# A change to a kernel

A Trainium2 kernel in Tile. Each change is traced through the code before it is run; then its result is given, and at the end why.

## The inputs

From the reference program:

~~~python
D_MODEL = 1024
BATCH = 1
SEQ = 256
DEPTH = 1
CHUNK = 64
Q_BLOCK = 128
EPS = 1e-6
FOX_HEADS = 4
FOX_DIM = 128
GDN_HEADS = 4
GDN_DK = 128
GDN_DV = 128
GDN_CONV = 4
SB_HEADS = 4
SB_DIM = 128
MEM_TOKENS = 256
MEM_HEADS = 4
MEM_DIM = 128
D_FF = 2816
FFN_CONV = 3
N_BRANCH = 3
FOX_W = FOX_HEADS * FOX_DIM
GDN_KW = GDN_HEADS * GDN_DK
GDN_VW = GDN_HEADS * GDN_DV
SB_W = SB_HEADS * SB_DIM
MEM_W = MEM_HEADS * MEM_DIM
IN_SPLITS = (
    FOX_W, FOX_W, FOX_W, FOX_HEADS,
    GDN_KW, GDN_KW, GDN_VW, GDN_HEADS, GDN_HEADS, GDN_VW,
    SB_W, SB_W, SB_W,
    N_BRANCH * D_MODEL,
)
N_IN = sum(IN_SPLITS)
RET_WIDTH = D_MODEL // 2
RET_HEADS = 4
RET_HEAD_DIM = RET_WIDTH // RET_HEADS
CONV_WIDTH = D_MODEL - RET_WIDTH
CONV_GROUPS = 8
CONV_K = 3
MIX_WIDTH = RET_WIDTH + CONV_WIDTH
IN_COLS = 4 * RET_WIDTH + 3 * CONV_WIDTH
CHUNK_2 = 128
ROPE_BASE = 10000.0
N_GROUPS = 8
EXPERTS_PER_GROUP = 8
N_EXPERTS = N_GROUPS * EXPERTS_PER_GROUP
TOP_K = 2
MOE_BLOCK = 128
def setup_inputs(seed=0):
    out = dict(first_inputs(seed))
    for name, value in second_inputs(seed + 1).items():
        if name != "x":
            out[name + "_2"] = value
    return out
def setup_inputs(seed=0):
    import zlib
    import numpy as np
    out = dict(_drawn_inputs(seed))
    spreads = {}
    factors = {'fox_qnorm': 5.192,
     'fox_knorm': 7.632,
     'gdn_onorm': 3.56,
     'gate_bias': 8.0,
     'norm_xq': 8.0,
     'norm_mem': 8.0,
     'mq_norm': 8.0,
     'mk_norm': 8.0,
     'ffn_conv_b': 4.565,
     'ret_gn_w_2': 5.577,
     'norm2_w_2': 3.207,
     'router_g_b_2': 8.0,
     'router_e_b_2': 8.0,
     'final_norm_w_2': 2.845}
    for name, (base, spread) in spreads.items():
        noise = np.random.default_rng([zlib.crc32(name.encode()), seed]).standard_normal(out[name].shape)
        drawn = base * np.exp(spread * noise) if base else spread * noise
        out[name] = __import__('jax').numpy.asarray(drawn.astype(out[name].dtype))
    for name, factor in factors.items():
        out[name] = (out[name] * factor).astype(out[name].dtype)
    return out
~~~

## The kernel

This version passes the check below. Parts that the changes do not touch are left out, as marked.

~~~python
import math
from contextlib import ExitStack
import numpy as np
import concourse.bass as bass
import concourse.tile as tile
from concourse import mybir
from concourse._compat import with_exitstack
F32 = mybir.dt.float32
F32R = mybir.dt.float32r
I32 = mybir.dt.int32
BF16 = mybir.dt.bfloat16
AF = mybir.ActivationFunctionType
ALU = mybir.AluOpType
AX = mybir.AxisListType
NEG = -1.0e30
EPS = 1e-6
P = 128
T = 256
D = 1024
NE = 64
CAP = 32
# ... lines 22 to 45 left out
    c1 = {}
# ... lines 47 to 128 left out
        self.fin, self.fin_t = {}, {}
# ... lines 130 to 182 left out
        self.fin[name] = self.fin.get(name, 0) + 1
        self.fin_t[name] = max(self.fin_t.get(name, 0.0), self.cur.ready if self.cur else 0.0)
    def wait(self, name, n=1):
# ... lines 186 to 194 left out
        self.tiles, self.per = tiles, per
# ... lines 196 to 208 left out
def kernel_body(ctx: ExitStack, tc: tile.TileContext, I: dict, out: bass.AP):
    nc = tc.nc
    sc = _Sched()
    ACT, DVE, POOL = _Engine(sc, "ACT", nc.scalar), _Engine(sc, "DVE", nc.vector), _Engine(sc, "POOL", nc.gpsimd)
    PE, SP = nc.tensor, nc.sync
    spawn, run, drain, done, wait, banks, STALL = sc.spawn, sc.run, sc.drain, sc.done, sc.wait, sc.banks, sc.STALL
    keep = ctx.enter_context(tc.tile_pool(name="keep", bufs=1))
    psum = ctx.enter_context(tc.tile_pool(name="psum", bufs=1, space=bass.MemoryType.PSUM))
    ctx.enter_context(tc.manual_schedule())
    def bank(tag, counted=True):
        if counted:
            sc.live[tag] += 1
            assert sc.live[tag] <= sc.cap[tag], tag
        return psum.tile([P, 512], F32, name="pb" + tag, tag=tag, bufs=sc.cap[tag])
# ... lines 223 to 226 left out
    def mm(o, l, r, start, stop):
        PE.matmul(o, l, r, start=start, stop=stop, skip_group_check=True)
        n = 1
        for d in r.shape[1:]:
            n *= d
        if r.dtype == F32R:
            sc.charge("PE", 0.00042 * n + 0.008 if n >= 256 else 0.21)
        else:
            sc.charge("PE", max(0.1, 0.00167 * n + 0.01))
    def tr(o, i, idt):
        PE.transpose(o, i, idt)
        sc.charge("PE", 0.11)
# ... lines 239 to 242 left out
    one = keep.tile([P, 1], F32, name="one")
    DVE.memset(one, 1.0)
    dmy = keep.tile([P, 1], F32, name="dmy")
    def table(f):
        ACT.activation(dmy, one, f)
    def copy(o, i, **k):
        ACT.activation(o, i, AF.Copy, **k)
# ... lines 250 to 271 left out
    ident, ones = c3("ident"), c3("ones")
# ... lines 273 to 275 left out
    eps = keep.tile([P, 1], F32, name="eps")
# ... lines 277 to 280 left out
    def warm(n):
        pb = bank("mm", False)
        for _ in range(n):
            nc.tensor.matmul(pb, wk, wk[:, None, :].to_broadcast([P, 4, P]), start=True, stop=True, skip_group_check=True)
# ... lines 285 to 296 left out
    def add_ring(tile, n, at=0):
# ... lines 298 to 315 left out
        ap, a, b, mode = specs[n // 2]
# ... lines 317 to 350 left out
    def convert(m):
        last = 2 * len(specs) - 1
# ... lines 353 to 406 left out
    small = ctx.enter_context(tc.tile_pool(name="small", bufs=1, side="right"))
# ... lines 408 to 422 left out
        return ap1.tile(shape, dt, name=name, tag=tag, bufs=sc.cap[tag])
    def s4(shape, name, dt=F32):
        return slot("s4", shape, name, dt)
    def s2(shape, name, dt=F32):
# ... lines 427 to 434 left out
            sq = small.tile([P, 256], F32, name="sqj", tag="sqj", bufs=2)
# ... lines 436 to 438 left out
        pb = bank("fg")
# ... lines 440 to 462 left out
        DVE.tensor_scalar(a, src, scale, EPS, op0=ALU.mult, op1=ALU.add)
        E = POOL
        DVE.tensor_scalar(q.bitcast(I32), a.bitcast(I32), 1, None, op0=ALU.arith_shift_right)
# ... lines 466 to 474 left out
        DVE.tensor_scalar(q, src, scale, EPS, op0=ALU.mult, op1=ALU.add)
        DVE.tensor_scalar(a, src, -0.5 * scale, -0.5 * EPS, op0=ALU.mult, op1=ALU.add)
        DVE.tensor_scalar(y.bitcast(I32), q.bitcast(I32), 1, None, op0=ALU.arith_shift_right)
# ... lines 478 to 482 left out
    def rsqrt_cols(t, dst, src, scale, cols):
        def each(f):
            for c in cols:
                f(*(v[:, c:c + 1] for v in (t[:, 0], t[:, 1], t[:, 2], dst, src)))
        each(lambda a, y, q, d, s: DVE.tensor_scalar(q, s, scale, EPS, op0=ALU.mult, op1=ALU.add))
        each(lambda a, y, q, d, s: DVE.tensor_scalar(a, s, -0.5 * scale, -0.5 * EPS, op0=ALU.mult, op1=ALU.add))
        each(lambda a, y, q, d, s: DVE.tensor_scalar(y.bitcast(I32), q.bitcast(I32), 1, None, op0=ALU.arith_shift_right))
        each(lambda a, y, q, d, s: DVE.tensor_scalar(y.bitcast(I32), y.bitcast(I32), -1.0, float(0x5f3759df),
                                                     op0=ALU.mult, op1=ALU.add))
        for r in range(3):
            each(lambda a, y, q, d, s: DVE.scalar_tensor_tensor(q, y, y, a, op0=ALU.mult, op1=ALU.mult))
            each(lambda a, y, q, d, s: DVE.scalar_tensor_tensor(d if r == 2 else y, q, 1.5, y, op0=ALU.add, op1=ALU.mult))
    def rsqrt_steps(dst, src, scale, n, near=False):
# ... lines 496 to 499 left out
    def rstd_steps(stt, name):
        ss, rstd, rstdB = stt
        s = small.tile([P, 2], F32, name="ssum", tag="ssum", bufs=2)
        DVE.tensor_reduce(s, ss, axis=AX.X, op=ALU.add)
# ... lines 504 to 515 left out
    def new_stats(nm, wide=True):
# ... lines 517 to 520 left out
        return ss, rstd, small.tile([P, T], F32, name="rstdB" + nm, tag="rstdB", bufs=2)
    def b2(rb_, n=2):
        return rb_[:, None, :].to_broadcast([P, n, T])
    def fm_piece(o, W, X, K, c0=0):
# ... lines 525 to 545 left out
        pb = bank("mm")
# ... lines 547 to 568 left out
        pb = bank("mm")
# ... lines 570 to 594 left out
    rstd, rstdB = st0[1], st0[2]
# ... lines 596 to 620 left out
        pb = bank("fg")
        yield from norm_sums([x for x, _, _ in items], pb)
# ... lines 623 to 641 left out
        DVE.tensor_scalar(pvc(n, 0, w), pvc(n, 0, w), 0.5, None, op0=ALU.mult)
# ... lines 643 to 645 left out
    def post_fm(name, c, pb):
# ... lines 647 to 667 left out
        elif name in ("gq", "gk", "gv"):
# ... lines 669 to 689 left out
            DVE.scalar_tensor_tensor(dst, dst, 1.0, y, op0=ALU.add, op1=ALU.mult)
            free("s2")
        elif name == "gt":
# ... lines 693 to 695 left out
            DVE.tensor_mul(g[:, cg:cg + 2], src, b2(rstdB))
            free("mm")
            yield
            for d in range(2):
                ACT.activation(g[:, cg + d], g[:, cg + d], AF.Tanh, scale=0.5, bias=pvc("gate_bias", b * 8 + 2 * cc + d))
        yield
        done(name)
    def post_tm(name, c, pb):
# ... lines 704 to 706 left out
        for i in range(2):
            copy(dst[:, i, c * 256:(c + 1) * 256], pb[:, i * T:(i + 1) * T], scale=rstd[:, i:i + 1])
# ... lines 709 to 711 left out
    def smalls():
        yield from banks(1)
        pb = bank("fg")
# ... lines 715 to 720 left out
        DVE.tensor_mul(smT[0:12], pb[0:12, 0:T], rstdB[0:12])
        yield
        for i in range(2):
            tr(pb[:, T + i * 16:T + i * 16 + 12], smT[0:12, i * P:(i + 1) * P], ident[0:12, 0:12])
# ... lines 725 to 735 left out
        def rbb(n):
            return rb[:, None, RB[n]:RB[n] + 4].to_broadcast([P, 2, 4])
# ... lines 738 to 742 left out
        ACT.activation(e, e, AF.Exp, scale=-1.0)
        ACT.activation(ea, rb[:, RB["gdn_a_log"]:RB["gdn_a_log"] + 4], AF.Exp)
        ACT.activation(bt, sm[:, :, 4:8], AF.Exp, scale=-1.0)
        ACT.activation(e, e, AF.Ln, bias=1.0)
        table(AF.Exp)
        yield
        DVE.tensor_scalar(bt, bt, 1.0, None, op0=ALU.add)
        DVE.reciprocal(bt, bt)
        DVE.scalar_tensor_tensor(lf, y[:, :, 0:8], 0.0, e, op0=ALU.max, op1=ALU.add)
        DVE.tensor_scalar(lf[:, :, 0:4], lf[:, :, 0:4], -1.0, None, op0=ALU.mult)
        DVE.scalar_tensor_tensor(lf[:, :, 4:8], lf[:, :, 4:8], -1.0, ea[:, None, :].to_broadcast([P, 2, 4]),
# ... lines 754 to 757 left out
    def blocks(o, l, r, q0, q1):
        for q in range(q0, q1):
            for a in range(2):
                s = slice(a * 64, a * 64 + 64)
                mm(o[s, q * 64:(q + 1) * 64], l[s, q], r[s, q] if len(r.shape) == 3 else r[s], True, True)
    def gdn():
# ... lines 764 to 770 left out
        DVE.tensor_mul(rG, c1("triL")[:, None, :].to_broadcast([P, 8, 64]), g8[:, :, None].to_broadcast([P, 8, 64]))
# ... lines 772 to 786 left out
        DVE.tensor_sub(nd, r2(pg, 8), gcs[:, 0:8, None].to_broadcast([P, 8, 64]))
        free("fg", "fg")
        dT, dC = g2("dT"), nd
        DVE.tensor_add(dT, nd, c1("dmT")[:, None, :].to_broadcast([P, 8, 64]))
        DVE.tensor_sub(dC, c1("dm")[:, None, :].to_broadcast([P, 8, 64]), nd)
# ... lines 792 to 801 left out
        DVE.tensor_mul(dC, dC, be8[:, :, None].to_broadcast([P, 8, 64]))
# ... lines 803 to 807 left out
        for r, p in ((ck, pk), (cq, pq)):
            for i in range(2):
                for h in range(4):
                    for a in range(2):
                        s = slice(i * P + a * 64, i * P + a * 64 + 64)
                        c = slice((i * 4 + h) * 64, (i * 4 + h + 1) * 64)
# ... lines 814 to 819 left out
        eyeb = c1("eye")[:, None, :].to_broadcast([P, 8, 64])
        L1 = g2("Lm")
        DVE.tensor_mul(L1, L, c1("M1")[:, None, :].to_broadcast([P, 8, 64]))
# ... lines 823 to 827 left out
        def lm(b):
            m = g2("Lm")
            POOL.tensor_mul(m, L, c1("M%d" % b)[:, None, :].to_broadcast([P, 8, 64]))
# ... lines 831 to 834 left out
        pb = bank("fg")
# ... lines 836 to 838 left out
        copy(rs(U), pb)
        free("fg")
        yield
        for b in (2, 4, 8, 16, 32):
# ... lines 843 to 851 left out
            copy(V[:, 4:8], r2(pb, 8)[:, 4:8])
# ... lines 853 to 879 left out
        for i in range(2):
            for h in range(4):
                for a in range(2):
                    s = slice(a * 64, a * 64 + 64)
# ... lines 884 to 886 left out
        for a in range(2):
            copy(wT[:, a].rearrange("p a b -> p (a b)"), pw[a])
        free("fg", "fg")
        yield
        for i in range(2):
            yield from banks(1)
            pb = bank("fg")
            for h in range(4):
                for a in range(2):
                    s = slice(a * 64, a * 64 + 64)
                    mm(pb[s, h * P:(h + 1) * P], U[s, i * 4 + h], vb[s, i, h * P:(h + 1) * P], True, True)
            yield
            copy(u[:, i], pb)
# ... lines 900 to 904 left out
        for n in range(4):
            i, a = divmod(n, 2)
            s = slice(a * 64, a * 64 + 64)
# ... lines 908 to 937 left out
            if n < 3:
                Sn = g2("St").rearrange("p a b -> p (a b)").rearrange("p (a b) -> p a b", a=4)
                if n:
                    DVE.tensor_mul(Sn, Sp, et[:, 16 + n * 4:20 + n * 4, None].to_broadcast([P, 4, P]))
# ... lines 942 to 950 left out
    def gdn_qg():
# ... lines 952 to 958 left out
        for i in range(2):
            yield from banks(2, "s2")
            rQ = s2([P, 4, P], "rQ")
            DVE.tensor_mul(rQ, c1("triB")[:, None, :].to_broadcast([P, 4, P]),
                           glog[:, i, 4:8, None].to_broadcast([P, 4, P]))
# ... lines 964 to 977 left out
        for i in range(2):
            for what in "kv":
# ... lines 980 to 982 left out
                for h in range(4):
                    tr(pb[:, h * P:(h + 1) * P], src[:, h, i * P:(i + 1) * P], ident)
                yield
                for d, w in ((kbg, "be"), (ktl, "et")) if what == "k" else ((vb, "beta"),):
                    DVE.tensor_mul(r2(d[:, i], 4), r2(pb, 4), sm[w][:, i * 4:i * 4 + 4, None].to_broadcast([P, 4, P]))
# ... lines 988 to 995 left out
    def gdn_out(i, po):
        yield from banks(1, "s2")
        sq = s2([P, 4, P], "osq")
        ACT.activation(rs(sq), po, AF.Square)
        yield
        r = smallA.tile([P, 2, 4], F32, name="orr", tag="orr", bufs=3)
        DVE.tensor_reduce(r[:, 0], sq, axis=AX.X, op=ALU.add)
        yield from rsqrt_steps(r[:, 1], r[:, 0], 1.0 / 128, 4)
        on = sq
        DVE.tensor_mul(on, r2(po, 4), r[:, 1, :, None].to_broadcast([P, 4, P]))
# ... lines 1006 to 1008 left out
        pb = bank("fg")
        for h in range(4):
            tr(pb[:, h * P:(h + 1) * P], on[:, h], ident)
# ... lines 1012 to 1020 left out
        if sc.fin.get("yb", 0) == 1:
# ... lines 1022 to 1024 left out
    def softmax_tail(Sb, hs, nk, vt, y, qs, scale=None, vwait=None):
# ... lines 1026 to 1028 left out
        for pb, hh in Sb:
            n = len(hh)
            DVE.tensor_reduce(mx[:, hh[0]:hh[0] + n], r2(pb[:, :n * N], n), axis=AX.X, op=ALU.max, negate=True)
        if scale is not None:
            yield from scale[1]
            for h in hs:
                DVE.tensor_mul(mx[:, h:h + 1], mx[:, h:h + 1], scale[0](h))
        yield
        Pb = []
        for pb, hh in Sb:
            yield from banks(1, "s2")
            pt = s2([P, len(hh), N], "pexp")
            for q, h in enumerate(hh):
                ACT.activation(pt[:, q], pb[:, q * N:(q + 1) * N], AF.Exp, bias=mx[:, h:h + 1],
                    scale=1.0 if scale is None else scale[0](h), accum_out=sm[:, h:h + 1])
# ... lines 1044 to 1046 left out
        DVE.reciprocal(sm[:, hs[0]:hs[0] + len(hs)], sm[:, hs[0]:hs[0] + len(hs)])
        for pt, hh in Pb:
            DVE.tensor_mul(pt, pt, sm[:, hh[0]:hh[0] + len(hh), None].to_broadcast([P, len(hh), N]))
# ... lines 1050 to 1053 left out
        per = 512 // (n * P)
        for k0 in range(0, nk, per):
# ... lines 1056 to 1058 left out
            for kt in range(k0, k0 + m):
                for pt, hh in Pb:
                    for q, h in enumerate(hh):
                        o = (kt - k0) * n + hs.index(h)
                        tr(pb[:, o * P:(o + 1) * P], pt[:, q, kt * P:(kt + 1) * P], ident)
# ... lines 1064 to 1068 left out
            if k0 == 0:
                copy(rs(t), pb[:, :m * n * P])
# ... lines 1071 to 1094 left out
    def fox(i):
        lf, fq, fk = t_["logf"], t_["fq"], t_["fk"]
        N = (i + 1) * P
        per = 512 // N
# ... lines 1099 to 1101 left out
        for pb, hh in Sb:
            for q, h in enumerate(hh):
# ... lines 1104 to 1106 left out
                mm(o, lf[:, 0, h:h + 1].to_broadcast([P, P]), cst1[:, oT:oT + N], False, False)
                if i == 1:
                    mm(o[:, P:], lf[:, 1, h:h + 1].to_broadcast([P, P]), c1("ntri"), False, False)
                mm(o[:, i * P:], identr, mfoxr, False, True)
                yield
        yield from softmax_tail(Sb, [0, 1, 2, 3], i + 1, lambda: t_["fv"], "ya", slice(i * P, (i + 1) * P),
# ... lines 1113 to 1120 left out
    def stick():
# ... lines 1122 to 1139 left out
        for b in range(3):
            e = s2([P, 512], "se")
            ACT.activation(e, zb[b], AF.Abs)
            ACT.activation(e, e, AF.Exp, scale=-1.0)
            sp.append(e)
            yield
        for b in range(3):
            ACT.activation(sp[b], sp[b], AF.Ln, bias=1.0)
        table(AF.Exp)
        yield
        for b in range(3):
            DVE.scalar_tensor_tensor(sp[b], zb[b], 0.0, sp[b], op0=ALU.max, op1=ALU.add)
# ... lines 1152 to 1185 left out
    def bg_a1():
        for n, (name, c, mode) in enumerate(order):
# ... lines 1188 to 1190 left out
            if n == 5:
                copy(identr, c1("ident"))
                copy(mfoxr, c1("mfox"))
                copy(msbr, c1("msb"))
# ... lines 1195 to 1210 left out
    def post_mix(b, n, ct, pb):
        g = t_["gates"][b * 2 + ct // 4][:, ct % 4:ct % 4 + 2]
        m = mixed[ct // 4][:, ct % 4:ct % 4 + 2]
        if n == 0:
            DVE.scalar_tensor_tensor(m, g, 1.0, r2(pb), op0=ALU.add, op1=ALU.mult)
# ... lines 1216 to 1218 left out
        t = s2([P, 2, T], "mt")
        DVE.scalar_tensor_tensor(t, g, 1.0, r2(pb), op0=ALU.add, op1=ALU.mult)
# ... lines 1221 to 1229 left out
        for d in range(2):
            k = ct + d
            copy(mixT[0][:, k], m[:, d], scale=0.5)
# ... lines 1233 to 1272 left out
    def mem_prep():
        yield
        yield from banks(6, "s4")
        mem.extend(s4([P, D], "memt") for i in range(2))
        memX.parts.extend(_Cat([s4([P, 4, T], "mX%d%d" % (q, r), F32R) for r in range(2)], 4) for q in range(2))
        for i in range(2):
            nc.gpsimd.dma_start(mem[i], I["mem"][0, i * P:(i + 1) * P, :])
# ... lines 1280 to 1320 left out
    def post_mv(c, pb):
        for i in range(2):
            copy(mv[:, i, c * 256:(c + 1) * 256], pb[:, i * T:(i + 1) * T], scale=stm[1][:, i:i + 1])
# ... lines 1324 to 1327 left out
    def mq_norm(c):
# ... lines 1329 to 1331 left out
        sq, pb = s4([P, 2, T], "nsq"), bank("fg")
        ACT.activation(rs(sq), rs(mq[:, 2 * c:2 * c + 2]), AF.Square)
# ... lines 1334 to 1354 left out
    def cross_tail(c, i, pb):
        hs = [2 * c, 2 * c + 1]
        yield from softmax_tail([(pb, hs)], hs, 2, lambda: mv, ym, slice(i * P, (i + 1) * P),
                                scale=(lambda h: rq[c][:, 2 * (h % 2) + i:2 * (h % 2) + i + 1], wait("rq%d" % c)), vwait=("mv%d" % c, 1))
        yield
        done("ym%d" % c)
        if sc.fin.get("ym0", 0) == 2:
            ym.ready = 4 if sc.fin.get("ym1", 0) == 2 else 2
# ... lines 1363 to 1378 left out
    def bg_mo():
# ... lines 1380 to 1392 left out
        table(AF.Silu)
        yield from banks(1, "mm")
        pb = bank("mm")
# ... lines 1396 to 1409 left out
    def post_up(f, pbs):
        yield from wait("rstd2")
        ap2 = pools["ap2"]
        ys = []
# ... lines 1414 to 1421 left out
        for w in range(2):
            y = ap2.tile([P, 2, T], F32, name="fy", tag="fy", bufs=4)
            ct = w * 22 + 2 * f
            for d in range(2):
                ACT.activation(y[:, d], pads[w][:, d, 2:], AF.Identity, scale=pvc("ffn_conv", 88 + ct + d),
                               bias=pvc("ffn_conv_b", ct + d))
            ys.append(y)
            yield
            for j in (1, 0):
                for d in range(2):
                    DVE.scalar_tensor_tensor(y[:, d], pads[w][:, d, j:j + T], pvc("ffn_conv", j * 44 + ct + d), y[:, d],
                                             op0=ALU.mult, op1=ALU.add)
            yield
        ACT.activation(ys[0], ys[0], AF.Silu)
        yield
        DVE.tensor_mul(ys[0], ys[0], ys[1])
# ... lines 1438 to 1440 left out
        yield from split(gh, gl, ys[0])
# ... lines 1442 to 1445 left out
    def down_part(f, kk, hf, W):
        gh, gl = gx[f]
        c = slice(hf * 512, hf * 512 + 512)
        for i in range(2):
            s = slice(i * P, (i + 1) * P)
            mm3(accs[2 * i + hf], (gh[:, kk, s], gl[:, kk, s]), (W[0][:, 0, c], W[1][:, 0, c]), f == 0 and kk == 0,
                f == NF - 1 and kk == 1)
    def ffn_end(hf):
        c = slice(hf * 512, hf * 512 + 512)
        for i in range(2):
            DVE.tensor_add(xres[:, i, c], xres[:, i, c], accs[2 * i + hf])
            free("fg")
        for q in range(2):
            spawn(xt_steps(xres, 2 * hf + q, X3[0], "norm1_w_2", st3[0]))
    X3 = [None]
    st3 = new_stats("n1")
    def bg_ffn():
        to_ffn()
        for f in range(NF + 2):
# ... lines 1465 to 1487 left out
            if f > 1:
# ... lines 1489 to 1494 left out
                if f < NF + 1:
                    for kk in range(2):
                        W = get_piece()
                        for hf in range(2):
                            down_part(f - 2, kk, hf, W)
                            yield
                else:
                    W = [get_piece(), get_piece(1)]
                    for hf in range(2):
                        for kk in range(2):
                            down_part(f - 2, kk, hf, W[kk])
                            yield
                        ffn_end(hf)
# ... lines 1508 to 1512 left out
    def to_m2():
# ... lines 1514 to 1521 left out
        pools["cst2"] = ap3r.tile([P, C2V.shape[1]], F32, name="cst2")
        nc.gpsimd.dma_start(pools["cst2"], I["cst2"])
# ... lines 1524 to 1535 left out
    def w2(shape, name):
        return pools["ap3"].tile(shape, F32, name=name, tag="r2", bufs=6)
# ... lines 1538 to 1546 left out
    def post_m2(name, c, pb):
        src = r2(pb)
        yield from wait("tables")
        if name in ("q", "k"):
# ... lines 1551 to 1553 left out
            for o in (0, 64):
                i = 64 - o
                DVE.scalar_tensor_tensor(t[o:o + 64], src[i:i + 64], s,
                                         rt["sr"][i:i + 64, None, :].to_broadcast([64, 2, T]), op0=ALU.mult, op1=ALU.mult)
# ... lines 1558 to 1560 left out
        elif name in ("v", "g"):
            for i in range(2):
                ACT.activation(rt[name][:, i, c * 256:(c + 1) * 256], src[:, i], AF.Silu if name == "g" else AF.Copy,
                    scale=rstd3[:, i:i + 1])
# ... lines 1565 to 1569 left out
        elif name == "u":
# ... lines 1571 to 1577 left out
            for d in range(2):
                copy(y[:, d], pad[:, d, 2:], scale=pvc("conv_w_2", 8 + 2 * c + d))
            yield
            for j in (1, 0):
                for d in range(2):
                    DVE.scalar_tensor_tensor(y[:, d], pad[:, d, j:j + T], pvc("conv_w_2", j * 4 + 2 * c + d), y[:, d],
                                             op0=ALU.mult, op1=ALU.add)
# ... lines 1585 to 1598 left out
    def retention():
# ... lines 1600 to 1604 left out
        for h in range(4):
            tr(pk[:, h * P:(h + 1) * P], k[:, h, 0:P], ident)
# ... lines 1607 to 1611 left out
        for h in range(4):
            copy(kdt[:, h], pk[:, h * P:(h + 1) * P], scale=c2("kd")[:, h:h + 1])
# ... lines 1614 to 1631 left out
        copy(rs(stt), pk)
        free("fg")
        yield
        for n in range(2):
            yield from banks(1)
            po = bank("fg")
            for h in range(4):
                c = slice(h * P, (h + 1) * P)
# ... lines 1640 to 1644 left out
    def ret_out(n, po):
        o3 = r2(po, 4)
        m = smallA.tile([P, 3, 4], F32, name="gnm", tag="gnm", bufs=2)
        DVE.tensor_reduce(m[:, 0], o3, axis=AX.X, op=ALU.add)
        DVE.tensor_scalar(m[:, 0], m[:, 0], 1.0 / 128, None, op0=ALU.mult)
        oc = w2([P, 4, P], "oc")
        DVE.tensor_sub(oc, o3, m[:, 0, :, None].to_broadcast([P, 4, P]))
# ... lines 1652 to 1654 left out
        ACT.activation(rs(sq), rs(oc), AF.Square)
        yield
        DVE.tensor_reduce(m[:, 1], sq, axis=AX.X, op=ALU.add)
        yield from rsqrt_steps(m[:, 2], m[:, 1], 1.0 / 128, 4, True)
        yield from wait("m_g", 2)
        DVE.tensor_mul(oc, oc, m[:, 2, :, None].to_broadcast([P, 4, P]))
        DVE.tensor_mul(rs(oc), rs(oc), rt["g"][:, n])
        done("rg")
        if sc.fin["rg"] == 2:
# ... lines 1664 to 1668 left out
        pb = bank("fg")
        for h in range(4):
            tr(pb[:, h * P:(h + 1) * P], oc[:, h], ident)
        yield
        y = sq
        DVE.tensor_mul(y, r2(pb, 4), pv[:, PV["ret_gn_w_2"]:PV["ret_gn_w_2"] + 4, None].to_broadcast([P, 4, P]))
# ... lines 1675 to 1679 left out
        if sc.fin["ret"] == 2:
# ... lines 1681 to 1699 left out
    class X4T:
        def __getitem__(self, idx):
            k = idx[1]
            if k not in x4:
                x4[k] = small.tile([P, T], F32, name="x4T", tag="rstdB", bufs=2)
# ... lines 1705 to 1711 left out
    nc.gpsimd.dma_start(wrt, I["wrt"].rearrange("(k p) n -> p k n", p=P))
# ... lines 1713 to 1716 left out
    def post_o2(c, pb):
        s = slice(c * 256, (c + 1) * 256)
# ... lines 1719 to 1728 left out
        for k in (2 * c, 2 * c + 1):
            for i in range(2):
                mm(plg[0][:, i * 72:(i + 1) * 72], x4[k][:, i * P:(i + 1) * P], wrt[:, k], sc.fin.get("lg", 0) == 0, False)
# ... lines 1732 to 1737 left out
    wg, wu, wd = I["w_gate_2"][0], I["w_up_2"][0], I["w_down_2"][0]
    LAST = (0, 512, 768, D)
# ... lines 1740 to 1742 left out
    for e in range(NE + 1):
        seq += [(e, r) for r in range(4) if e < NE] + [(e - 1, r) for r in (4, 5, 6)[:3 if e == NE else 2] if e > 0]
    first, seq = seq[:NR], seq[NR:]
    assert seq[0][1] == 0 or seq[0][1] > 3
    seq = [k for k in seq if k[1] not in (2, 3) or k[0] == NE - 1]
    wide, narrow, loaded = [], [], []
    def load(slot, key, n=1):
# ... lines 1750 to 1753 left out
        elif e == NE - 1:
            c0, c1 = LAST[r - 4:r - 2]
            src = wd[e, :, c0:c1].rearrange("(k p) n -> p k n", p=P)
            t = slot.view([P, 4, c1 - c0])
        else:
            src = wd[e, (r - 4) * 256:(r - 3) * 256, :].rearrange("(p k) n -> p k n", p=P)
            t = slot.view([P, 2, D])
        SP.dma_start(t, src)
# ... lines 1762 to 1770 left out
    def late(shape):
        for rg in (narrow, wide):
            for x in rg:
                if not any(k in chunks for k in x.keys) and not (seq and x is rg[0]):
                    rg.remove(x)
                    return x.view(shape)
        raise RuntimeError("no slot")
    def load_chunks():
        while seq:
            rg, n = (wide, 2) if seq[0][1] < 4 else (narrow, 1)
            if seq[0][1] > 3 and seq[0][0] == NE - 1 and any(k in chunks for k in rg[0].keys):
# ... lines 1782 to 1786 left out
            if seq[0][1] < 4 and seq[0][0] == NE - 1:
# ... lines 1788 to 1794 left out
    warm(11)
# ... lines 1796 to 1801 left out
    mp = ctx.enter_context(tc.tile_pool(name="mp", bufs=1))
    mb = ctx.enter_context(tc.tile_pool(name="mb", bufs=1, side="right"))
    mqs = ExitStack()
    mq = mqs.enter_context(tc.tile_pool(name="mq", bufs=1, side="right"))
# ... lines 1806 to 1808 left out
    rsd = mp.tile([P, 2], F32, name="rsd")
    s_ = mq.tile([P, 2], F32, name="s4s")
    DVE.tensor_reduce(s_, st4[0], axis=AX.X, op=ALU.add)
    rsqrt_cols(mq.tile([P, 3, 2], F32, name="rsdt"), rsd, s_, 1.0 / D, (0, 1))
    pb = plg[0]
    def mt(shape, name, pool=mq):
        return pool.tile(shape, F32, name="r_" + name)
    lg = mt([P, 2, 72], "lg")
    for i in range(2):
        DVE.scalar_tensor_tensor(lg[:, i], pb[:, i * 72:(i + 1) * 72], rsd[:, i:i + 1],
                                 rb[:, RB["router_g_b_2"]:RB["router_g_b_2"] + 72], op0=ALU.mult, op1=ALU.add)
    free("fg")
    for i in range(2):
        copy(xp[:, i], xres[:, i].rearrange("q (p k) -> q k p", k=8), scale=rsd[:, i:i + 1])
    table(AF.Exp)
    Y = [bank("fg", False) for q in range(4)]
    for i in range(2):
        for hf in range(2):
            mm(Y[2 * i + hf], ident, xres[:, i, hf * 512:(hf + 1) * 512], True, False)
    warm(12)
# ... lines 1829 to 1832 left out
    def bc8(t):
        return t[:, :, None].to_broadcast(s8)
    prio = c3("prio")
    def first_max(dst, v, name):
        m, q, pm = mt([P, 2], name + "m"), mt(s8, name + "q"), mt([P, 2], name + "p")
        DVE.tensor_reduce(m, v, axis=AX.X, op=ALU.max)
        for i in range(2):
            DVE.scalar_tensor_tensor(q[:, i], v[:, i], m[:, i:i + 1], prio, op0=ALU.is_equal, op1=ALU.mult)
        DVE.tensor_reduce(pm, q, axis=AX.X, op=ALU.max)
        DVE.tensor_tensor(dst, q, bc8(pm), op=ALU.is_equal)
        return m
    gsel = mt(s8, "gsel", mp)
    gm = first_max(gsel, lg[:, :, 0:8], "g")
    em, el = mt([P, 2, 8, 8], "em"), mt(s8, "el")
    DVE.tensor_mul(em, lg[:, :, 8:72].rearrange("p i (g e) -> p i g e", g=8),
                   gsel[:, :, :, None].to_broadcast([P, 2, 8, 8]))
    DVE.tensor_reduce(el, em.rearrange("p i g e -> p i e g"), axis=AX.X, op=ALU.add)
    o1, o2, el2 = mt(s8, "o1"), mt(s8, "o2"), mt(s8, "el2")
    m1 = first_max(o1, el, "t1")
    DVE.scalar_tensor_tensor(el2, o1, -3.0e38, el, op0=ALU.mult, op1=ALU.add)
    first_max(o2, el2, "t2")
    m8 = mt(s8, "m8", mp)
    DVE.tensor_add(m8, o1, o2)
    M = mq.tile([P, 2, 8, 8], BF16, name="M")
    DVE.tensor_mul(M, gsel[:, :, :, None].to_broadcast([P, 2, 8, 8]), m8[:, :, None, :].to_broadcast([P, 2, 8, 8]))
# ... lines 1858 to 1864 left out
    gp, ep, gz, ez = mt(s8, "gp", mp), mt(s8, "ep", mp), mt([P, 2], "gz", mp), mt([P, 2], "ez", mp)
# ... lines 1866 to 1869 left out
    table(AF.Silu)
    R1 = mt([P, 2, 64], "R1", mp)
    DVE.scalar_tensor_tensor(R1, pr[:, 0:128].rearrange("p (i e) -> p i e", i=2), 1.0, M64, op0=ALU.add, op1=ALU.mult)
# ... lines 1873 to 1882 left out
    wide += [regroup(t, r, 2) for t, n in ((rA, 4), (big["B"], 6), (big["C"], 2), (rX, 2), (rE, 2)) for r in range(0, n, 2)]
    narrow += [regroup(t, r, 1) for t, r in ((big["C"], 2), (rD, 0), (rE, 2), (rE, 3), (rR, 0), (rF, 0))]
    lap = {k: n for n, k in enumerate(loaded)}
    for rg in (wide, narrow):
        rg.sort(key=lambda x: max(lap[k] for k in x.keys))
    def gates():
        DVE.tensor_reduce(gz, gp, axis=AX.X, op=ALU.add)
        DVE.tensor_reduce(ez, ep, axis=AX.X, op=ALU.add)
        DVE.reciprocal(gz, gz)
        DVE.reciprocal(ez, ez)
        DVE.tensor_mul(ep, ep, bc8(ez))
        g8, den = mt(s8, "g8", mp), mt([P, 2], "den", mp)
        DVE.tensor_mul(g8, ep, m8)
        DVE.tensor_reduce(den, g8, axis=AX.X, op=ALU.add)
        DVE.reciprocal(den, den)
        DVE.tensor_mul(den, den, gz)
        DVE.tensor_mul(g8, g8, bc8(den))
        DVE.tensor_mul(G.rearrange("p i (g e) -> p i g e", g=8), gsel[:, :, :, None].to_broadcast([P, 2, 8, 8]),
                       g8[:, :, None, :].to_broadcast([P, 2, 8, 8]))
        DVE.scalar_tensor_tensor(Gov, R1, CAP + 0.5, G, op0=ALU.is_gt, op1=ALU.mult)
        DVE.tensor_reduce(cm, pr[:, 128:192], axis=AX.X, op=ALU.max)
        DVE.tensor_scalar(nov, cm, CAP + 0.5, float(NE), op0=ALU.is_gt, op1=ALU.mult)
    G, Gov, cm = mt([P, 2, 64], "G", mp), mt([P, 2, 64], "Gov", mp), mt([P, 1], "cm", mp)
    nov = mp.tile([P, 1], I32, name="nov")
    io = c3("io")
    xg = {}
    def onehot(dst, q4):
        DVE.tensor_tensor(dst, io.rearrange("p (e s) -> p e s", e=4)[:, None].to_broadcast([P, 2, 4, CAP]),
                          R1[:, :, q4 * 4:q4 * 4 + 4, None].to_broadcast([P, 2, 4, CAP]), op=ALU.is_equal)
    def gather(q4):
        oh = mb.tile([P, 2, 4, CAP], F32, name="oh", tag="oh", bufs=1)
        onehot(oh, q4)
        xt = xg[q4] = mb.tile([P, 8, P], F32, name="xt", tag="xt", bufs=1)
        for kh in range(2):
            pb = bank("mm", False)
            for k in range(4):
                for i in range(2):
                    mm(pb[:, k * P:(k + 1) * P], xp[:, i, kh * 4 + k], oh[:, i].rearrange("p e s -> p (e s)"),
                       i == 0, i == 1)
            DVE.tensor_mul(xt[:, kh * 4:kh * 4 + 4], r2(pb, 4),
                           pvc("norm2p", kh * 4, 4)[:, :, None].to_broadcast([P, 4, P]))
            yield
    def weights_of(q4):
        S4 = small.tile([P, 2, 4, CAP], F32, name="S4", tag="rstdB", bufs=2)
        onehot(S4, q4)
        DVE.tensor_mul(S4, S4, G[:, :, q4 * 4:q4 * 4 + 4, None].to_broadcast([P, 2, 4, CAP]))
        pb = bank("mm", False)
        for i in range(2):
            tr(pb[:, i * P:(i + 1) * P], S4[:, i].rearrange("p e s -> p (e s)"), ident)
# ... lines 1932 to 1937 stand in the diff
        tT, ab, wt_ = late([P, 8, T]), late([P, 16, P]).rearrange("p (a b) n -> p a b n", a=2), late([P, 2, D])
        a, b, w = ab[:, 0], ab[:, 1], wt_[:, 0]
        with tc.For_i(0, n) as ei:
            gc = small.tile([P, 2, 1], F32, name="ov_g", tag="ssum", bufs=2)
            DVE.tensor_copy(gc, Gov[:, :, bass.ds(ei, 1)])
            for k in range(8):
                pb = bank("mm", False)
                for i in range(2):
                    mm(pb[:, i * P:(i + 1) * P], xp[:, i, k], ident, True, True)
                DVE.tensor_scalar(tT[:, k], pb[:, 0:T], pvc("norm2p", k), None, op0=ALU.mult)
            for f in range(4):
                c = slice(f * P, (f + 1) * P)
                SP.dma_start(a, wg[bass.ds(ei, 1)].rearrange("o (p k) n -> p (o k) n", p=P)[:, :, c])
                SP.dma_start(b, wu[bass.ds(ei, 1)].rearrange("o (p k) n -> p (o k) n", p=P)[:, :, c])
                SP.dma_start(w, wd[bass.ds(ei, 1), c, :].rearrange("o p n -> p (o n)"))
                pb = bank("mm", False)
                for x, wt in enumerate((a, b)):
                    for k in range(8):
                        mm(pb[:, x * T:(x + 1) * T], wt[:, k], tT[:, k], k == 0, k == 7)
                hh = mb.tile([P, T], F32, name="ov_h", tag="hh", bufs=1)
                ACT.activation(hh, pb[:, 0:T], AF.Silu)
                DVE.tensor_mul(hh, hh, pb[:, T:])
                for i in range(2):
                    for hf in range(2):
                        po = bank("mm", False)
                        mm(po, hh[:, i * P:(i + 1) * P], w[:, hf * 512:(hf + 1) * 512], True, True)
# ... lines 1964 to 1969 stand in the diff
        gu = bank("mm", False)
        es = slice((e % 4) * CAP, (e % 4 + 1) * CAP)
        for k in range(8):
            for q in range(4):
                w = ck_[(k // 4) * 2 + q // 2]
                mm(gu[q * 32:(q + 1) * 32, 0:256], xt[:, k, es], w[:, k % 4, (q % 2) * 256:(q % 2) * 256 + 256],
                   k == 0, k == 7)
            if e >= NE - 1 and k % 2:
                warm(1)
        h = mb.tile([P, 256], F32, name="hh", tag="hh", bufs=1)
        ACT.activation(h[64:], gu[0:64, 0:256], AF.Silu)
        DVE.tensor_mul(h[64:], h[64:], gu[64:, 0:256])
        return h
    def turn(h, e):
        hc = h[64:].rearrange("q (c p) -> q c p" if e == NE - 1 else "q (p c) -> q c p", c=2)
        pt = bank("fg", False)
        for c in range(2):
            tr(pt[:, c * 64:(c + 1) * 64], hc[:, c], ident[64:, 64:])
        gT = mb.tile([P, 2, 64], F32, name="gT", tag="gT", bufs=1)
        DVE.tensor_copy(rs(gT), pt[:, 0:P])
        return gT
    def down(e, gT):
        dn = bank("mm", False)
        for hf in range(2):
            w = chunks.pop((e, 4 + hf))
            for c in range(2):
                for q in range(4):
                    mm(dn[q * 32:(q + 1) * 32, 0:256], gT[:, c, hf * 32:(hf + 1) * 32],
                       w[:, c, q * 256:(q + 1) * 256], hf == 0 and c == 0, hf == 1 and c == 1)
        if e % 4 == 0:
            ys[e // 4] = mb.tile([P, D], F32, name="ye", tag="ye", bufs=1)
        out_rows(e, dn, 0, 256)
    def out_rows(e, dn, c0, w):
# ... lines 2003 to 2011 stand in the diff
            w = chunks.pop((e, 4 + r))
            for c in range(4):
# ... lines 2014 to 2043 stand in the diff
    ys, gT = {}, None
    for e in range(NE):
        load_chunks()
        h = gate_up(e)
        nxt = gather(e // 4 + 1) if e % 4 == 3 and e < NE - 1 else iter(())
        next(nxt, None)
        if 0 < e < NE - 1:
            down(e - 1, gT)
        next(nxt, None)
        if e >= NE - 1:
            warm(3)
        gT, g0 = turn(h, e), gT
# ... lines 2056 to 2086 stand in the diff
    arrays = {"pv": np.concatenate([pvv, a["norm2_w_2"].reshape(128, 8)], 1),
              "rb": np.concatenate([a[n].reshape(1, -1) for n, _ in RB_ITEMS], 1),
              "wsm": np.ascontiguousarray(np.concatenate([a["w_in"][0][:, O_FF:O_FF + 4], a["w_in"][0][:, O_GB:O_GB + 4],
                                                          a["w_in"][0][:, O_GA:O_GA + 4]], 1)),
              "wrt": np.ascontiguousarray(np.concatenate([a["router_g_w_2"][0],
                                                          a["router_e_w_2"][0].transpose(1, 0, 2).reshape(D, 64)], 1)),
              "cst1": C1V, "cst2": C2V, "cst3": C3V}
    for n in ("x", "mem", "w_in", "w_oa", "w_ob", "w_oc", "w_out", "w_mq", "w_mkv", "w_mo", "w_up", "w_down", "w_in_2",
              "w_o_2", "w_gate_2", "w_up_2", "w_down_2"):
        arrays[n] = a[n]
    arrays["fnw"] = a["final_norm_w_2"].reshape(1, D)
    return arrays
def kernel(**inputs):
    import concourse.bacc as _bacc
    import concourse.tile as _tile
    from concourse.bass_utils import run_bass_kernel_spmd as _run
    nc = _bacc.Bacc("TRN2", target_bir_lowering=False, num_devices=1)
    arrays = prepare(inputs)
    aps = {n: nc.dram_tensor(f"in_{n}_dram", v.shape, mybir.dt.from_np(v.dtype), kind="ExternalInput").ap()
           for n, v in arrays.items()}
    o = nc.dram_tensor("out_0_dram", (1, T, D), F32, kind="ExternalOutput").ap()
    with _tile.TileContext(nc) as tc:
        kernel_body(tc, aps, o)
    r = _run(nc, [{f"in_{n}_dram": v for n, v in arrays.items()}], core_ids=[0])
    return r.results[0]["out_0_dram"]
~~~

## The check

Each version is built for the chip and then run in the instruction-level simulator with its race detector on. The run must end, and the outputs must be finite and agree with the reference within bounds. A version can fail by a data race, a semaphore race, a deadlock, NaN or inf, wrong values, a read of memory that it has not written, or a refusal by the build. The simulator fills memory that was never written with NaN and refuses most reads of bytes that still belong to an earlier tile. Tile gives a tile its slot at its first write; tiles of one tag take their slots in the order in which the code first writes them, while other ready work may be reordered; a deadlock over slots is found when the kernel is built. The race detector takes semaphore waits and drains, with what follows from them, as order. Queue order serves between TensorE's matmuls and transposes, except in the row-tile case below; on another engine it does not order a compute instruction's write after an earlier compute instruction's read, whatever the distance. It also counts as data races, when nothing orders them, two engines on one PSUM bank and 32-partition quadrant, reads included; two matmuls from different row tiles of one tiling mode into one bank and quadrant; and two Pool instructions in which different Q7 cores both read or both write the same 16 partitions, the cores being counted from each operand's start partition. A wait on an engine's compute instruction covers its earlier compute instructions. Most reads of SBUF or PSUM bytes last written under another tensor's name are refused, padding included.

## Change 1, to the kernel above

~~~diff
--- before.py
+++ after.py
@@ -1932,6 +1932,18 @@
         S = small.tile([P, T], F32, name="Se", tag="sqj", bufs=2)
         ACT.copy(S, pb[:, :T])
         return S
+    def weights_last():
+        S4 = small.tile([P, 2, 4, CAP], F32, name="S4", tag="rstdB", bufs=2)
+        shape = [P, 2, 4, CAP]
+        DVE.tensor_tensor(S4, io.rearrange("p (e s) -> p e s", e=4)[:, None].to_broadcast(shape),
+                          R1[:, :, NE - 1:, None].to_broadcast(shape), op=ALU.is_equal)
+        DVE.tensor_mul(S4, S4, G[:, :, NE - 1:, None].to_broadcast(shape))
+        pb = bank("mm", False)
+        for i in range(2):
+            tr(pb[:, i * P:(i + 1) * P], S4[:, i].rearrange("p e s -> p (e s)"), ident)
+        S = small.tile([P, T], F32, name="Sl", tag="sqj", bufs=2)
+        ACT.copy(S, pb[:, :T])
+        return S
     def overflow():
         n = nc.values_load(nov[0:1, 0:1], min_val=0, max_val=NE,
                            skip_runtime_bounds_check_because="it is 0 or the number of experts")
@@ -1964,6 +1976,37 @@
                         t = wt_[:, 1, hf * 512:(hf + 1) * 512]
                         DVE.tensor_scalar(t, po, gc[:, i], None, op0=ALU.mult)
                         DVE.tensor_add(Y[2 * i + hf], Y[2 * i + hf], t)
+            sums_of(0)
+            sums_of(1)
+            roots()
+    fs, fr, ft = mt([P, 2, 2], "fs", mp), mt([P, 2, 2], "fr", mp), mt([P, 3, 2], "ft", mp)
+    last = {}
+    def sums_of(hf):
+        fin, xout = last["fin"], last["xout"]
+        s = slice(hf * 512, (hf + 1) * 512)
+        for i in range(2):
+            ACT.activation(fin[:, 1, s], Y[2 * i + hf], AF.Square, accum_out=fs[:, i, hf:hf + 1])
+            if not hf:
+                DVE.tensor_mul(xout[:, i, s], Y[2 * i], fin[:, 0, s])
+    def roots():
+        DVE.tensor_reduce(fr[:, 0], fs, axis=AX.X, op=ALU.add)
+        ACT.activation(ft[:, 0], fr[:, 0], AF.Sqrt, scale=1.0 / D, bias=eps)
+        DVE.tensor_scalar(ft[:, 1], fr[:, 0], -0.5 / D, -0.5 * EPS, op0=ALU.mult, op1=ALU.add)
+        DVE.reciprocal(ft[:, 0], ft[:, 0])
+        y, a, q, r = ([t[:, i:i + 1] for i in range(2)] for t in (ft[:, 0], ft[:, 1], ft[:, 2], fr[:, 1]))
+        for i in range(2):
+            DVE.scalar_tensor_tensor(q[i], y[i], y[i], a[i], op0=ALU.mult, op1=ALU.mult)
+        for i in range(2):
+            DVE.scalar_tensor_tensor(r[i], q[i], 1.5, y[i], op0=ALU.add, op1=ALU.mult)
+    def write_out():
+        fin, xout = last["fin"], last["xout"]
+        for i in range(2):
+            r = fr[:, 1, i:i + 1]
+            rows_ = slice(i * P, (i + 1) * P)
+            copy(xout[:, i, 0:512], xout[:, i, 0:512], scale=r)
+            DVE.scalar_tensor_tensor(xout[:, i, 512:], Y[2 * i + 1], r, fin[:, 0, 512:], op0=ALU.mult, op1=ALU.mult)
+            (SP, nc.scalar)[i].dma_start(out[0, rows_, 0:512], xout[:, i, 0:512])
+            SP.dma_start(out[0, rows_, 512:], xout[:, i, 512:])
     def gate_up(e):
         xt = xg[e // 4]
         ck_ = [chunks.pop((e, r)) for r in range(4)]
@@ -2003,9 +2046,11 @@
         y = ys[e // 4][(e % 4) * CAP:(e % 4 + 1) * CAP]
         for q in range(4):
             (DVE.tensor_copy if q % 2 or w < 256 else ACT.copy)(y[:, c0 + q * w:c0 + (q + 1) * w], dn[q * 32:(q + 1) * 32, 0:w])
-    def last_down(gT, S):
+    def last_down(gT, S, S1):
         e = NE - 1
         dn = [bank("mm", False) for r in range(3)]
+        yl = mb.tile([P, T], F32, name="yl", tag="oh", bufs=1)
+        o = [c // 4 for c in LAST]
         def mms(r):
             c0, c1 = LAST[r:r + 2]
             n = (c1 - c0) // 4
@@ -2014,30 +2059,36 @@
                 for q in range(4):
                     mm(dn[r][q * 32:(q + 1) * 32, 0:n], gT[:, c % 2, c // 2 * 32:(c // 2 + 1) * 32],
                        w[:, c, q * n:(q + 1) * n], c == 0, c == 3)
-        def rows(r):
-            c0, c1 = LAST[r:r + 2]
-            out_rows(e, dn[r], c0, (c1 - c0) // 4)
+            DVE.tensor_copy(yl[:, o[r]:o[r + 1]], dn[r][:, 0:n])
         def share(r):
+            n = o[r + 1] - o[r]
             for i in range(2):
-                combine_one(e // 4, S, i, *LAST[r:r + 2])
-        warm(4)
+                for q in range(4):
+                    c = LAST[r] + q * n
+                    b = slice(q * 32, (q + 1) * 32)
+                    mm(Y[2 * i + c // 512][:, c % 512:c % 512 + n], S1[b, i * P:(i + 1) * P], yl[b, o[r]:o[r + 1]], False,
+                       r != 1 and q == 3)
+        for i in range(2):
+            for hf in range(2):
+                c = slice(hf * 512, hf * 512 + 512)
+                mm(Y[2 * i + hf], S[0:96, i * P:(i + 1) * P], ys[e // 4][0:96, c], False, False)
+        table(AF.Sqrt)
         mms(0)
         mms(1)
-        rows(0)
-        rows(1)
         share(0)
         mms(2)
-        rows(2)
+        sums_of(0)
         share(1)
         share(2)
+        sums_of(1)
+        roots()
         overflow()
-    def combine_one(q4, S, i, c0, c1):
-        mm(Y[2 * i + c0 // 512][:, c0 % 512:c0 % 512 + c1 - c0], S[:, i * P:(i + 1) * P], ys[q4][:, c0:c1], False,
-           q4 == NE // 4 - 1)
+        write_out()
     def combine(q4, S):
         for i in range(2):
             for hf in range(2):
-                combine_one(q4, S, i, hf * 512, hf * 512 + 512)
+                c = slice(hf * 512, hf * 512 + 512)
+                mm(Y[2 * i + hf], S[:, i * P:(i + 1) * P], ys[q4][:, c], False, False)
     for _ in gather(0):
         pass
     gates()
@@ -2056,31 +2107,17 @@
         if e % 4 == 1:
             S = weights_of(e // 4)
         if e == NE - 2:
-            fin = late([P, 2, D])
-            nc.gpsimd.dma_start(fin[:, 0], I["fnw"].to_broadcast([P, D]))
+            last["fin"] = late([P, 2, D])
+            nc.gpsimd.dma_start(last["fin"][:, 0], I["fnw"].to_broadcast([P, D]))
+            S1 = weights_last()
         if e == NE - 1:
-            xout = late([P, 2, D])
+            last["xout"] = late([P, 2, D])
             down(e - 1, g0)
-            last_down(gT, Sq)
+            last_down(gT, Sq, S1)
         if e % 4 == 0 and e > 0:
             combine(e // 4 - 1, Sq)
         if e % 4 == 2:
             Sq = S
-    fs, fr, ft = mt([P, 2, 2], "fs", mp), mt([P, 2, 2], "fr", mp), mt([P, 3, 2], "ft", mp)
-    halves = [(i, hf, slice(hf * 512, (hf + 1) * 512)) for i in range(2) for hf in range(2)]
-    for i, hf, s in halves:
-        ACT.activation(fin[:, 1, s], Y[2 * i + hf], AF.Square, accum_out=fs[:, i, hf:hf + 1])
-        if not hf:
-            DVE.tensor_mul(xout[:, i, s], Y[2 * i + hf], fin[:, 0, s])
-    DVE.tensor_reduce(fr[:, 0], fs, axis=AX.X, op=ALU.add)
-    rsqrt_cols(ft, fr[:, 1], fr[:, 0], 1.0 / D, (0, 1))
-    for i, hf, s in halves:
-        r = fr[:, 1, i:i + 1]
-        if hf:
-            DVE.scalar_tensor_tensor(xout[:, i, s], Y[2 * i + hf], r, fin[:, 0, s], op0=ALU.mult, op1=ALU.mult)
-        else:
-            copy(xout[:, i, s], xout[:, i, s], scale=r)
-        SP.dma_start(out[0, i * P:(i + 1) * P, s], xout[:, i, s])
 def prepare(inputs):
     a = {k: np.ascontiguousarray(np.asarray(v)) for k, v in inputs.items()}
     pvv = np.concatenate([a[n].reshape(-1, 128) for n, _ in PV_ITEMS], 0).T
~~~

### Trace

1. The hunks, in order.
- Hunk 1 adds `weights_last`: `S4` (tag `rstdB`, bufs 2), one `mm` bank with two transposes, `S` named `Sl` (tag `sqj`, bufs 2).
- Hunk 2 appends `sums_of(0)`, `sums_of(1)`, `roots()` to the `overflow` loop body, moves `fs`, `fr`, `ft` up, and defines `sums_of`, `roots` (ACT Sqrt, DVE reciprocal, one Newton step) and `write_out`.
- Hunk 3 gives `last_down` the argument `S1`, a tile `yl` [P, 256] (tag `oh`, bufs 1) and `o` = [0, 128, 192, 256].
- Hunk 4 replaces `rows` by one DVE copy into `yl`, rewrites `share` as 32-row matmuls into `Y`, adds a 96-row combine, drops `warm(4)`, inlines `combine_one`.
- Hunk 5 stores `fin` and `xout` in `last`, calls `weights_last` at e = 62, removes the old epilogue.

2. Values of `weights_last`. `R1[:, :, 63:, None]` is [P, 2, 1, 1], broadcast to [P, 2, 4, 32]. The passing `onehot` compares the same `io` view with the rank of each of four experts, so `io` must repeat one slot pattern per e. `S4` then holds expert 63's gated one-hot four times. After the transposes, `Sl[q*32 + s, i*128 + t]` is the weight of token t of tile i in slot s, the same for q = 0..3. All 256 columns of `pb[:, :T]` are written by the two transposes before `ACT.copy` reads them.

3. Does tag `sqj` run out of slots? `weights_of(14)` at e = 57 takes one slot, `weights_of(15)` at e = 61 the other. `Sl` at e = 62 needs the slot of S(14). Its last reader is `combine(14, Sq)` at e = 60, earlier in the code. S(15) and `Sl` then live together: two tiles, two slots. For `rstdB`, each `S4` is finished once its transposes have run.

4. Tag `oh`. `oh` is [P, 2, 4, 32] = 256 fp32 = 1024 bytes per partition, and `yl` [P, 256] is also 1024 bytes, so the slot does not grow. The last `oh` belongs to `gather(15)` at e = 59, whose matmuls come long before `yl` is first written.

5. Three `dn` banks from tag `mm`. The list existed before. `dn[0]` and `dn[1]` are now released by the copy inside `mms`, earlier than `rows` released them, and the `warm(4)` bank is gone. Slot pressure falls.

6. What `yl` holds. `mms(r)` writes `dn[r][q*32:(q+1)*32, 0:n]` for q = 0..3, covering all 128 partitions, with n = 128, 64, 64. The copies fill `yl` columns 0:128, 128:192, 192:256. Quadrant q holds output columns `LAST[r] + q*n` onward for expert 63's 32 slots. Each range is copied before its `share`: `share(0)` after `mms(0)`, `share(1)` and `share(2)` after `mms(2)`.

7. The 96-row combine. `ys[15]` is allocated in `down(60)` at e = 61; `down(61)` at e = 62 and `down(62, g0)` at e = 63 fill rows 32:64 and 64:96 through `out_rows`, four pieces of 256 columns each. Rows 96:128 are never written now, and `ys[e // 4][0:96, c]` does not read them. `Sq` was set to S(15) at e = 62. Start is False, so the product adds onto the `xres` seed written with start True.

8. `share` by hand. Both operands are sliced by `b = slice(q * 32, (q + 1) * 32)`, so the contraction is 32 rows starting at partition 0, 32, 64, 96. The output is `Y[...][:, ...]`, all 128 partitions.
- r = 0, i = 0: c = 0, 128, 256, 384, `c // 512` = 0, all four into `Y[0]`. i = 1: all four into `Y[2]`.
- r = 1, i = 0: c = 512, 576, 640, 704, into `Y[1]` columns 0:64 up to 192:256.
- r = 2, i = 1: c = 768, 832, 896, 960, into `Y[3]` columns 256:320 up to 448:512.
The arithmetic matches step 6: each column range gets expert 63's term exactly once.

9. Are the four matmuls of one i ordered? The Trainium skill, "TensorE: Matmul & The Clock Gate", states that a matmul's row tile follows from the start partition of its SBUF operands, and that 32-row slices at different multiples of 32 run concurrently. So q = 0..3 are four different row tiles of one tiling mode (32 rows, 128 columns). Each `Y[j]` is one `bank("fg", False)` tile of [P, 512] fp32, one 2 KiB bank, and every matmul writes all four quadrants of it.

10. What stands between q = 0 and q = 1? Nothing is issued there; the `mm` calls are consecutive on PE. Their columns, 0:128 and 128:256, are disjoint, and Tile gives two TensorE instructions on one bank queue order only, which does not serve across row tiles. A wait for the `yl` copy is a wait on DVE and says nothing about the earlier matmul's completion. The Trainium skill, "PSUM — Partial Sum Buffer", states that different row tiles may not access one bank at the same time, that software has to synchronise them, and that such a pair raises the collision error. The check counts two matmuls from different row tiles of one tiling mode into one bank and quadrant as a data race. The pair q = 0, q = 1 of `share(0)`, i = 0, on `Y[0]` meets that rule in straight-line code.

11. The neighbouring matmuls differ in kind. `mms`, `down` and `gate_up` slice the output partitions by q, so those are column tiles on separate quadrants with full 128-row operands. `blocks` pairs row half a with output half a, again separate quadrants. Only the new `share` puts several row tiles on the same quadrants of one PSUM tile.

12. `sums_of(0)` after `share(0)`. `Y[0]` and `Y[2]` are complete by then. ACT Square and DVE `tensor_mul` both read `Y[2 * i]`; Tile serialises two engines on one bank of a tensor. `fin[:, 1, s]` is scratch output, `fin[:, 0]` comes from the DMA at e = 62, and `xout[:, i, 0:512]` is written here before `write_out` reads it.

13. `roots`. All four `fs` entries are written before the reduce. y = 1/sqrt(ss/D + eps), a = -0.5(ss/D + EPS), r = (y·y·a + 1.5)·y, a correct Newton step. The line that fills `eps` is left out. `scalar_tensor_tensor` operands all start at partition 0. Sqrt and the DVE reciprocal are legal on their engines.

14. `overflow` and `write_out`. With n = 0 the sums from before the loop stand; otherwise each trip rewrites `fs`, `xout[:, i, 0:512]` and `fr` from the updated `Y`, without accumulating on `xout`. `fs`, `fr`, `ft` and `last` exist when `overflow` is called. The four DMAs cover disjoint parts of `out`, one issued from the ACT queue, which may issue plain DMAs. The removed epilogue held no explicit waits. `late` is called as often as before.

15. Weighing. Slots, first writes and arithmetic close in steps 2 to 8 and 12 to 14, and no printed operand breaks a build rule: start partitions 0, 32, 64, 96 are legal tile positions. The one fault is in step 10, present on every schedule and repeated in all six groups of `share`. The forecast is a data race, a PSUM bank conflict between row-tile matmuls, first reported on `Y[0]` in `share(0)`.

Verdict before the run: it fails with a data race (chance of passing: 7 in 100).

### Result

The version failed with a data race.

~~~text
PsumBankConflict: PSUM bank conflict (core 0): PE WRITE(pbfg_8125) and the earlier PE WRITE(pbfg_8125) both use PSUM bank 3, partitions 0-31, and nothing orders them: the earlier instruction is PE instruction #9028 and engine PE is only synchronized with PE instructions through #9011. PSUM collision: two Tensor Engine matmuls from different row tiles (stationary operands at SBUF partitions 0 and 32, tiling mode 32x128) write the same PSUM bank quadrant (partitions 0-127 and 0-127) without ordering. The PE array runs different row tiles of one tiling mode concurrently; on trn2 this is NRT error 1004 (PSUM_COLLISION) at 4 or more fp32 columns per matmul and silently wrong sums at 1-2 columns.
Prior Instruction I-13058 :  PE Matmult wait:S[DVE_49]>=1185 out=[dt.float32@pbfg_8125_set:[[512, 128], [1, 128]]] in=[dt.float32@yl_13018_set:[[256, 32], [1, 128]], dt.float32@Sl_12939_set:[[256, 32], [1, 128]]] start_tensor_calc=False stop_tensor_calc=False tile_size=(32, 128) tile_position=(0, 0) 
Current Instruction I-13059 :  PE Matmult out=[dt.float32@pbfg_8125_set+128:[[512, 128], [1, 128]]] in=[dt.float32@yl_13018_set+8192:[[256, 32], [1, 128]], dt.float32@Sl_12939_set+8192:[[256, 32], [1, 128]]] start_tensor_calc=False stop_tensor_calc=False tile_size=(32, 128) tile_position=(32, 0) 
~~~

## Trying a fix

Step 10 of the trace found this fault. The writes to `pbfg_8125` are q = 0 and q = 1 of `share(0)`, i = 0: `Sl` and `yl` rows from partitions 0 and 32, outputs at columns 0 and 128 of one bank. A repair has to put all four products in one row tile.

~~~diff
--- before.py
+++ after.py
@@ -2051,4 +2051,9 @@
         dn = [bank("mm", False) for r in range(3)]
         yl = mb.tile([P, T], F32, name="yl", tag="oh", bufs=1)
+        Sm = mb.tile([P, 4, T], F32, name="Sm", tag="xt", bufs=1)
+        DVE.memset(Sm, 0.0)
+        for q in range(4):
+            b = slice(q * 32, (q + 1) * 32)
+            DVE.tensor_copy(Sm[b, q], S1[b])
         o = [c // 4 for c in LAST]
         def mms(r):
@@ -2066,6 +2071,5 @@
                 for q in range(4):
                     c = LAST[r] + q * n
-                    b = slice(q * 32, (q + 1) * 32)
-                    mm(Y[2 * i + c // 512][:, c % 512:c % 512 + n], S1[b, i * P:(i + 1) * P], yl[b, o[r]:o[r + 1]], False,
+                    mm(Y[2 * i + c // 512][:, c % 512:c % 512 + n], Sm[:, q, i * P:(i + 1) * P], yl[:, o[r]:o[r + 1]], False,
                        r != 1 and q == 3)
         for i in range(2):
~~~

Every `share` matmul now contracts all 128 rows, so queue order serves. `Sm` is zero outside quadrant q and `yl` is finite in every row, so each sum keeps only its own term. `Sm` needs 1024 fp32 per partition, exactly the `xt` slot, whose last readers are in `gate_up(63)`, earlier in the code. The single copy per piece stays. What remains is a fault hidden behind the first, in the repeated sums inside the `overflow` loop or in `write_out`. Chance of passing: 86 in 100.

The patched version passed the check.

The pass confirms that 128-row operands through `Sm` remove the conflict and that the values agree; the patched version was not run on a chip. The patch cures the fault. It gives up the 32-row contraction and adds a memset and four copies on DVE, which wait for the `xt` slot. "A repair has to put all four products in one row tile" is too strong: a completion wait between the row tiles would also order them.

## Why change 1 failed

The rule comes from the message and from the Trainium skill, "PSUM — Partial Sum Buffer", which agree: different row tiles of one tiling mode must not write one bank and quadrant unordered. The fault is one that a chip would meet too: the page gives error 1004 from 4 fp32 columns per matmul, and these have 128 or 64 (not run on a chip). Before the change, `combine_one` used 128-row operands, one row tile, so queue order sufficed.

The trace in hindsight. The forecast was right. Steps 9 and 10 decided it, and they hold. The columns in step 8 and the six groups (3 × 2) in step 15 recount correctly. Step 2 inferred the contents of `io`, step 13 could not see the fill of `eps`, and step 11's "Only the new `share`" covers left-out matmuls. The first run stopped at the conflict, so it did not check the values through `Sl`, `yl` and the 96-row combine. The patched version keeps all three, with `Sl` read through `Sm`, and it passed; no second fault showed.

To carry over. When a change slices both matmul operands by partition ranges such as `q * 32`, list the PSUM bank and quadrants that each slice's matmul writes. Different row tiles of one tiling mode on the same bank and quadrant collide even at disjoint columns, unless a wait or an explicit drain orders them.
